# A change to a kernel

A Trainium2 kernel in raw Bass. Each change is traced through the code before it is run; then its result is given, and at the end why.

## The inputs

From the reference program:

~~~python
D_MODEL = 1024
BATCH = 1
SEQ = 256
DEPTH = 2
GRID_W = 64
CTX_LEN = 256
N_MIXERS = 3
MIX_CONV = 0
MIX_ATTN = 1
MIX_MLSTM = 2
NORM_EPS = 1e-6
FFN_HIDDEN = 2816
CONV_WIDTH = 3
ATTN_HEAD_DIM = 128
ATTN_Q_HEADS = D_MODEL // ATTN_HEAD_DIM
ATTN_KV_HEADS = 2
ATTN_GROUP = ATTN_Q_HEADS // ATTN_KV_HEADS
ATTN_Q_DIM = ATTN_Q_HEADS * ATTN_HEAD_DIM
ATTN_KV_DIM = ATTN_KV_HEADS * ATTN_HEAD_DIM
ATTN_QKV_DIM = ATTN_Q_DIM + 2 * ATTN_KV_DIM
Q_BLOCK = 128
ROPE_THETA = 10000.0
MLSTM_HEADS = 4
MLSTM_DV = D_MODEL // MLSTM_HEADS
MLSTM_DK = MLSTM_DV // 2
MLSTM_CHUNK = 64
MLSTM_KD = MLSTM_HEADS * MLSTM_DK
MLSTM_N_GATES = 4 * MLSTM_HEADS
MLSTM_KVG_DIM = MLSTM_KD + D_MODEL + MLSTM_N_GATES
MLSTM_IN_DIM = MLSTM_KVG_DIM + MLSTM_KD + D_MODEL
N_MEM = 256
D_MIX = D_MODEL
SB_HEADS = 8
SB_HEAD_DIM = (D_MIX // 2) // SB_HEADS
SB_WIDTH = SB_HEADS * SB_HEAD_DIM
SB_BLOCK = 128
RET_HEADS = 4
RET_HEAD_DIM = (D_MIX // 2) // RET_HEADS
RET_WIDTH = RET_HEADS * RET_HEAD_DIM
def setup_inputs(seed=0):
    out = dict(first_inputs(seed))
    for name, value in second_inputs(seed + 1).items():
        if name != "x":
            out[name + "_2"] = value
    return out
def setup_inputs(seed=0):
    import zlib
    import numpy as np
    out = dict(_drawn_inputs(seed))
    spreads = {}
    factors = {'attn_q_g': 6.551,
     'attn_k_g': 6.704,
     'mix_norm_2': 3.548,
     'sb_norm_2': 4.801,
     'ret_norm_2': 5.603,
     'xa_norm_2': 8.0,
     'mem_norm_2': 7.642,
     'peer_norm_2': 8.139,
     'final_norm_2': 32.161}
    for name, (base, spread) in spreads.items():
        noise = np.random.default_rng([zlib.crc32(name.encode()), seed]).standard_normal(out[name].shape)
        drawn = base * np.exp(spread * noise) if base else spread * noise
        out[name] = jnp.asarray(drawn.astype(out[name].dtype))
    for name, factor in factors.items():
        out[name] = (out[name] * factor).astype(out[name].dtype)
    return out
~~~

## The kernel

This version passes the check below. Parts that the changes do not touch are left out, as marked.

~~~python
from contextlib import ExitStack, contextmanager
import numpy as np
P = 128
D = 1024
KD = D // P
TOK = 256
F = 2816
KF = F // P
SLOTS = 4
MOD_UNITS = 144
MOD_TILE = [3, 0, 4, 5, 1, 6, 2, 7]
MOD_BY_PE, MOD_BY_DVE = (1, 4, 6), (0, 2, 3, 5, 7)
EARLY = 2 * KD
LATE_PAIRS = (MOD_UNITS - EARLY) // 2
# ... lines 15 to 22 left out
HD = 128
QH, KVH = 8, 2
SBH, SBD = 8, 64
RH = 4
XH = 4
PH, PK, NK = 8, 16, 128
SPAN = 384
CTX, LAT = slice(0, TOK), slice(TOK, 2 * TOK)
# ... lines 31 to 46 left out
LAYER_VECS = 40
# ... lines 48 to 64 left out
    def next(self, k=1):
        self.n += k
        return self.at(self.n)
# ... lines 68 to 84 left out
def two_blocks(nc, io):
# ... lines 86 to 90 left out
    with ctx:
        def sb(name, cols, dt=f32):
# ... lines 93 to 105 left out
        layer_vecs = sb("layer_vecs", LAYER_VECS)
# ... lines 107 to 119 left out
            def take(self, name, cols, dt=f32, **dims):
                start, self.at = self.at, self.at + cols
                assert self.at <= self.end, (name, self.at - self.end)
                tile = nc.alloc_sbuf_tensor_at(name, [P, cols], dt, offset=region + 4 * start)[:, :]
                if dims:
                    (k, n), = dims.items()
                    tile = tile.rearrange(f"p ({k} t) -> p {k} t", **{k: n})
                return tile
# ... lines 128 to 134 left out
        def arena(first=0):
            return Area(arena_at + first, arena_cols - first)
# ... lines 137 to 141 left out
        x1 = area.take("x1", KD * 512, k=KD)
        h1 = area.take("h1", KD * 512, k=KD)
        squares1 = h1
# ... lines 145 to 169 left out
        av = area.take("av", 4 * 256, c=4)
        area.at += AHEAD
        ao_hi = area.take("ao_hi", QH * TOK, f32r, k=QH)
        ao_lo = area.take("ao_lo", QH * TOK, f32r, k=QH)
        area = arena()
        x2 = area.take("x2", KD * TOK, k=KD)
        h2 = area.take("h2", KD * TOK, k=KD)
        squares2 = h2
        squares0 = arena(KD * TOK * 3).take("squares0", KD * TOK, k=KD)
        area.at += AHEAD
        mixed_hi = area.take("mixed_hi", KD * TOK, f32r, k=KD)
        mixed_lo = area.take("mixed_lo", KD * TOK, f32r, k=KD)
# ... lines 182 to 192 left out
        stick = area.take("stick", SBH * SPAN)
        decayed = area.take("decayed", RH * SPAN)
        heads_o = area.take("heads_o", 4 * TOK, c=4)
# ... lines 196 to 202 stand in the diff
        x_k = arena(base).take("x_k", KD * TOK, k=KD)
        x_v = arena(z_at).take("x_v", 2 * D, s=2)
        area = arena(z_at + SBH * SPAN)
        x_q = area.take("x_q", KD * TOK, k=KD)
        area.at += AHEAD
        x_o_hi = area.take("x_o_hi", KD * TOK, f32r, k=KD)
        x_o_lo = area.take("x_o_lo", KD * TOK, f32r, k=KD)
        area = arena(base)
# ... lines 211 to 230 left out
        h2_hi = h2_area.take("h2_hi", KD * TOK, f32r, k=KD)
        h2_lo = h2_area.take("h2_lo", KD * TOK, f32r, k=KD)
# ... lines 233 to 260 left out
        after = P * len(MIX_CONSTS)
# ... lines 262 to 266 left out
        ps = [ps_pairs[n // 2][:, n % 2 * 512:(n % 2 + 1) * 512] for n in range(8)]
# ... lines 268 to 272 left out
        def by_halves(tile):
            return tile.rearrange("p (a t) -> p a t", a=2)
        def unpaired(bank):
# ... lines 276 to 283 stand in the diff
        def gain_col(layer, sub, tile, stream):
            c = ((layer * 3 + sub) * KD + tile) * 2 + stream
            return gain[:, c:c + 1]
# ... lines 287 to 291 left out
        unit_used = sem("unit_used")
        for name in [
# ... lines 294 to 299 left out
            "split",
# ... lines 301 to 326 left out
        S = sems
# ... lines 328 to 331 left out
        def _(sp):
# ... lines 333 to 364 left out
            sp.dma_start(x1[:, :, CTX], io["ctx"]).then_inc(x_loaded, 16)
            sp.dma_start(x1[:, :, LAT], io["x"]).then_inc(x_loaded, 16)
# ... lines 367 to 378 left out
            for n in range(4):
# ... lines 380 to 385 left out
                for half in range(2):
                    begun = SLOTS if n == half == 0 else 0
# ... lines 388 to 390 left out
            for layer in range(LAYERS):
# ... lines 392 to 401 left out
                def acts_load(pair, slot, stored=1):
                    if stored:
                        sp.wait_ge(S[f"spilled{slot}"], spilled[slot].next(16 * stored))
                    sp.dma_start(acts_in[:, 2 * slot:2 * slot + 2, :], acts_dram[pair]).then_inc(S[f"acts_back{slot}"], 16)
# ... lines 406 to 423 left out
            for half, ready in enumerate(("left_ready", "right_ready")):
                sp.wait_ge(S[ready], 2)
# ... lines 426 to 454 left out
        def _(pe):
# ... lines 456 to 458 left out
            def take():
                slot = unit.n % SLOTS
                pe.wait_ge(S["low_ready"], unit.next())
                return [part[:, slot * UNIT:(slot + 1) * UNIT] for part in (high, low)]
# ... lines 463 to 466 left out
            def paired3(out, a, b, start, stop, **more):
                return product3(pairs_of(out), a, [in_pairs(part) for part in b], start, stop, **more)
# ... lines 469 to 488 left out
            def pair(hi, lo):
                return lambda k: (hi[:, k, :], lo[:, k, :])
            def pair_rows(hi, lo):
                return lambda k, s: (hi[:, k, s * P:(s + 1) * P], lo[:, k, s * P:(s + 1) * P])
            def wait(name, k=1):
                pe.wait_ge(S[name], T[name].next(k))
# ... lines 495 to 526 left out
            def project_first(outs, rhs, per_tile=1):
                w = [take() for _ in outs]
                def parts(n, k):
                    return [part[:, k * P:(k + 1) * P] for part in w[n]], [in_pairs(part) for part in rhs[n](k)]
                banks = [pairs_of(out) for out in outs]
                for k in range(KD // 2):
                    wait("normed", per_tile)
# ... lines 534 to 537 left out
                    wait("split")
# ... lines 539 to 541 left out
                T["normed"].next(per_tile * (KD - KD // 2))
                for n in range(len(outs)):
                    for k in range(KD // 2, KD):
                        if n == 0:
                            wait("split")
# ... lines 547 to 566 left out
            def down_tiles(cols):
# ... lines 568 to 571 left out
                rhs = pair(up_hi, up_lo) if t == 512 else pair(up3_hi, up3_lo)
                def tile(o, ready=None):
                    wait("residual_added")
                    for k0, nk in DOWN:
                        project(ps[4 + o % 2][:, 0:t], rhs, nk, k0, HALF, ready)
                for o in range(4):
                    tile(o, None if o else hidden_tile)
# ... lines 579 to 587 stand in the diff
            def project_couple(outs, rhs, ready):
                w = [take() for _ in outs]
                def tiles(n, ks):
                    for k in ks:
                        if n == 0:
                            ready(k)
                        mm = paired3(outs[n], [part[:, k * P:(k + 1) * P] for part in w[n]], rhs(k), k == 0, k == KD - 1)
                    return mm
                for n in range(len(outs)):
                    tiles(n, range(KD - 1))
                for n in range(len(outs)):
                    tiles(n, (KD - 1,)).then_inc(unit_used, 1)
            def to_sbuf(n, rhs, t, fresh=False, rows=0, between=None, ready=None):
# ... lines 601 to 607 left out
                for u in range(4 * fresh, n):
                    if u >= 4:
                        pe.wait_ge(S["evacuated"], T["evacuated"].at(first + u - 3))
                    if not ready or u >= 2:
# ... lines 612 to 620 left out
            def scores(items, q, k, nk, keys):
                def score(n):
                    h, qt = items[n]
                    for j in range(nk):
# ... lines 625 to 631 stand in the diff
                    for kt in range(key_tiles):
                        mm = pe.transpose(ps[2 + n % 2][:, kt * P:(kt + 1) * P], probs[:, n % 2, kt * P:(kt + 1) * P], ident)
                    mm.then_inc(S["flipped"], 1)
                def weigh_values(n):
                    h = items[n][0]
                    wait("flip_copied")
                    if n >= 2:
                        wait("split")
                    for o in range(n_out):
                        for kt in range(key_tiles):
                            mm = pe.matmul(ps[4 + n % 2][:, o * P:(o + 1) * P], v(h, o, kt),
                                           probs_t[:, n % 2, kt * P:(kt + 1) * P], start=(kt == 0),
                                           stop=(kt == key_tiles - 1))
                    mm.then_inc(S["pv_ready"], 1)
                count = len(items)
                for n in range(count + 3):
                    if scored <= n < count:
                        score(n)
                    if n >= 3:
# ... lines 651 to 656 stand in the diff
            for s in range(2):
                for half in range(2):
                    col = s * D + half * 512
                    mm = pe.matmul(ps[2 + 2 * s + half][:, :], ones_row, cond_row[:, col:col + 512], start=True, stop=True)
# ... lines 661 to 758 left out
            project_rows([ps[2 + s][:, 0:KVH * HD] for s in range(4)], pair_rows(h1_hi, h1_lo), KVH * HD, between=last_queries)
            T["evacuated"].next(4)
            wait("head_ready", 2)
            items = [(h, qt) for h in range(QH) for qt in range(2)]
            score = scores(items, lambda h, j, qt: q_heads[:, h, qt * P:(qt + 1) * P], lambda h, j: qk[:, 4 + h // 4, :], 1, 512)
# ... lines 764 to 772 stand in the diff
            def layer_sums():
                wait("gathered")
                pe.wait_ge(S["squared"], T["squared"].value())
# ... lines 776 to 780 left out
            for layer in range(LAYERS):
                def tile_scaled(k):
                    wait("normed")
                    wait("split")
                def between_first(u, first):
                    if u == 1:
                        layer_sums()
                    if u == 2:
                        norm_scale(whole, alone=False)
# ... lines 790 to 799 left out
                def memory_keys(c, bank):
                    project(ps[bank][:, 0:TOK], pair(mem_hi, mem_lo))
# ... lines 802 to 805 left out
                def memory_values(half, banks):
                    project_rows([ps[n][:, :] for n in banks], pair_rows(mem_hi, mem_lo), 512)
                    T["evacuated"].next(2)
                wait("mix_loaded", 16)
                for hd in range(SBH):
                    if hd >= 4:
                        wait("z_copied")
                    part = slice(hd % 2 * SBD, (hd % 2 + 1) * SBD)
                    q, k = sb_q[part, hd // 2, :], sb_k[part, hd // 2, :]
# ... lines 815 to 821 stand in the diff
                wait("z_copied", 4)
                for hd in range(SBH):
                    wait("stick_in")
# ... lines 825 to 895 left out
                out_tiles(pair(mixed_hi, mixed_lo), TOK, gained=True)
                items = [(hd, qt) for hd in range(XH) for qt in range(2)]
                score = scores(items, lambda hd, j, qt: x_q[:, 2 * hd + j, qt * P:(qt + 1) * P],
                               lambda hd, j: x_k[:, 2 * hd + j, :], 2, TOK)
                def between_queries(u, first):
                    if u == 4:
                        norm_sums(squares2, whole, alone=False)
                    if u >= 5:
                        pe.wait_ge(S["evacuated"], T["evacuated"].at(first + u))
# ... lines 905 to 913 stand in the diff
                for u in range(4):
                    for c in query_tiles(u):
                        if c == 15:
                            wait("tile_low", KD)
                        if c >= 4:
                            pe.wait_ge(S["split"], T["split"].at(split + c - 3))
# ... lines 920 to 923 left out
                    if u == 0:
                        norm_sums(squares2, whole, alone=False)
                    pe.wait_ge(S["split"], T["split"].at(split + 4 * u + 4))
# ... lines 927 to 1008 left out
        def _(act):
            T = tallies()
            all_t = list(T.values())
            def wait(name, k=1):
                act.wait_ge(S[name], T[name].next(k))
# ... lines 1014 to 1034 left out
            def residual_squares(x, sq, cols, units, table=True, gained=None):
                if table:
                    act.preload_act_table_set("sqrt_and_others")
                for o in range(KD):
                    first = x is x1 and o == KD - 1
                    used(units - first)
                    T["residual_added"].next()
                    act.wait_ge(S["residual_added"], T["residual_added"].value(2))
                    if gained:
                        hi, gain_at = gained
                        act.activation(hi[:, o, :], x[:, o, :], ACT.Copy, scale=gain_at(o))                            .then_inc(S["normed"], 1)
                    square(x, sq, o, cols, ps[7][:, TOK:2 * TOK] if sq is squares2 else None)
# ... lines 1047 to 1051 left out
            def shift(layer, sub, streams):
                wait("vectors_ready")
                for k in range(KD):
                    for cols, stream in streams:
                        wait("scaled")
# ... lines 1057 to 1066 stand in the diff
            def late_load(slot, pair):
                act.wait_ge(S["late_used"], T["late_used"].value(1))
                act.dma_start(late_raw[:, slot * 2 * UNIT:(slot + 1) * 2 * UNIT], io["mod_late"][pair])\
                    .then_inc(S[f"late_full{slot}"], 16)
            def activate_tiles(n, func, t, late=None, last=False):
                def tile(f, pair):
                    wait("unit_used")
                    wait("product_ready")
                    act.activation(by_halves(act_out[:, f % 2, 0:t]), unpaired(ps[f % 2][:, 0:t]), func).then_inc(S["activated"], 1)
                    if pair is not None:
                        late_load((late + f + 1) % 2, pair + 1)
# ... lines 1078 to 1086 left out
            def to_sbuf(outs, func=ACT.Copy, first=0):
                for u, out in enumerate(outs, first):
                    wait("unit_used")
                    act.activation(by_halves(out), unpaired(ps[u % 4][:, 0:out.shape[-1]]), func).then_inc(S["evacuated"], 1)
                    refill()
            def rows_to_sbuf(outs, units, bank=0):
                used(units)
                for s, out in enumerate(outs):
                    act.activation(out, ps[bank + s][:, 0:out.shape[-1]], ACT.Copy).then_inc(S["evacuated"], 1)
            def softmax_heads(items, scale, keys, out, n_out, ahead=None):
                def flip(n):
                    wait("flipped")
                    act.activation(probs_t[:, n % 2, 0:keys], ps[2 + n % 2][:, 0:keys], ACT.Copy)\
                        .then_inc(S["flip_copied"], 1)
                def result(n):
                    wait("pv_ready")
                    act.activation(out(*items[n]), ps[4 + n % 2][:, 0:n_out * P].rearrange("p (o t) -> p o t", o=n_out),
                                   ACT.Copy).then_inc(S["o_copied"], 1)
                def exponentials(n):
                    wait("max_ready")
                    act.activation(probs[:, n % 2, 0:keys], score_bank(n)[:, 0:keys], ACT.Exp,
                                   bias=stats[:, 2 + n % 2:3 + n % 2], scale=scale(n),
                                   accum_out=stats[:, 4 + n % 2:5 + n % 2]).then_inc(S["exp_ready"], 1)
                count = len(items)
                if ahead:
                    exponentials(0)
                    ahead()
                for n in range(count + 3):
                    if n >= 3:
                        result(n - 3)
                    if 2 <= n < count + 2:
                        flip(n - 2)
                    if n < count and not (ahead and n == 0):
                        exponentials(n)
# ... lines 1121 to 1130 left out
            act.activation(sum_row, ps[7][0:1, :], ACT.Copy).then_inc(S["row_kept"], 1)
# ... lines 1132 to 1137 left out
            two, one = [(CTX, 1), (LAT, 0)], [(LAT, 0)]
# ... lines 1139 to 1161 left out
            def heads_to_sbuf(parts, first):
                for u, (out, squared) in enumerate(parts):
# ... lines 1164 to 1166 left out
                    act.activation(by_halves(squared), bank, ACT.Square).then_inc(S["evacuated"], 1)
# ... lines 1168 to 1180 left out
            for s in range(4):
                act.activation(av[:, s, :], ps[2 + s][:, 0:KVH * HD], ACT.Copy).then_inc(S["evacuated"], 1)
            T["evacuated"].next(14)
            softmax_heads([(h, qt) for h in range(QH) for qt in range(2)], lambda n: head_inverse[:, 8 + n:9 + n], 512,
                          lambda h, qt: ao_hi[:, h:h + 1, qt * P:(qt + 1) * P], 1)
            residual_squares(x1, squares1, LAT, 1)
            act.wait_ge(loaded, 32)
            ffn(1, 2, LAT, one, (None, None), x2, squares0, (h2_hi, lambda k: vecs2[:, k:k + 1]))
            whole = slice(0, TOK)
            for layer in range(LAYERS):
                used(2)
                roots(whole)
                act.dma_start(mem_raw, io["mem"]).then_inc(S["mem_loaded"], 16)
                act.dma_start(tables_m, io["tables_m"]).then_inc(S["mix_loaded"], 16)
                used(6)
                wait("mem_loaded", 16)
                squares(mem_raw, mem_squares, whole, ps[7][:, TOK:2 * TOK])
# ... lines 1198 to 1204 stand in the diff
                    used(1)
                    wait("evacuated")
                    act.activation(r_g[:, c, :], r_g[:, c, :], ACT.Silu).then_inc(S["gate_ready"], 1)
                act.preload_act_table_set("natural_log_exp_and_others")
                for hd in range(SBH):
                    wait("z_ready")
                    act.activation(z[:, hd * SPAN:(hd + 1) * SPAN], ps[hd % 4][:, 0:SPAN], ACT.Copy, scale=SBD ** -0.5)\
                        .then_inc(S["z_copied"], 1)
                for half in range(2):
                    wait("z_copied", 4)
                    part = slice(half * 4 * SPAN, (half + 1) * 4 * SPAN)
                    act.activation(soft[:, part], z[:, part], ACT.Abs).then_inc(S["act_step"], 1)
                    wait("act_step")
                    act.activation(soft[:, part], soft[:, part], ACT.Exp, scale=-1.0).then_inc(S["act_step"], 1)
                    wait("act_step")
                    act.activation(soft[:, part], soft[:, part], ACT.Ln, bias=1.0).then_inc(S["soft_ready"], 1)
                def memory_keys(c, bank):
                    wait("unit_used")
                    act.activation(by_halves(x_k[:, c, :]), unpaired(ps[bank][:, 0:TOK]), ACT.Copy).then_inc(S["evacuated"], 1)
# ... lines 1224 to 1231 left out
                for hd in range(SBH):
                    wait("stick_arg")
                    part = stick[:, hd * SPAN:(hd + 1) * SPAN]
                    act.activation(part, part, ACT.Relu, scale=-1.0).then_inc(S["act_step"], 1)
                    wait("act_step")
                    act.activation(part, part, ACT.Exp, scale=-1.0).then_inc(S["stick_exp"], 1)
# ... lines 1238 to 1267 left out
                residual_squares(x2, squares2, whole, 1, table=False, gained=(h2_hi, layer_gain(16)))
                to_sbuf([x_q[:, c, :] for c in range(5)])
                roots(whole)
# ... lines 1271 to 1273 left out
                def last_queries():
                    wait("unit_used")
                    act.activation(by_halves(x_q[:, KD - 1, :]), unpaired(ps[(KD - 1) % 4][:, 0:TOK]), ACT.Copy)\
                        .then_inc(S["evacuated"], 1)
                    refill()
                softmax_heads([(hd, qt) for hd in range(XH) for qt in range(2)], lambda n: query_scale[:, n % 2:n % 2 + 1], TOK,
                              lambda hd, qt: x_o_hi[:, 2 * hd:2 * hd + 2, qt * P:(qt + 1) * P], 2, last_queries)
                residual_squares(x2, squares2, whole, 1, gained=(mixed_hi, layer_gain(32)))
# ... lines 1282 to 1288 stand in the diff
                        wait("unit_used")
                        act.activation(by_halves(p_q_hi[:, c, :]), unpaired(ps[c % 4][:, 0:TOK]), ACT.Copy)\
                            .then_inc(S["evacuated"], 1)
# ... lines 1292 to 1295 left out
                    if u == 0:
                        roots(whole)
                        wait("key_scale")
                    wait("unit_used")
                    for s in range(2):
                        act.activation(scores[:, s, 4 * u:4 * u + 4, :],
                                       ps[key_bank(u) + s][:, :].rearrange("p (c k) -> p c k", c=4), ACT.Copy,
# ... lines 1303 to 1314 left out
                def spill(j, pair):
                    act.wait_ge(S["gelu_done"], T["gelu_done"].value())
                    act.dma_start(acts_dram[pair], acts_out[:, j % 4 - 1:j % 4 + 1, :]).then_inc(S[f"spilled{j // 2 % 2}"], 16)
# ... lines 1318 to 1333 left out
                for a, out in ((2, gates_of), (0, picked[:, 1, :]), (1, picked[:, 0, :])):
                    wait("choice_flipped")
                    act.activation(out, ps[4 + a][:, 0:TOK], ACT.Copy).then_inc(S["picked_ready"], 1)
                def keep_spread(g, first):
                    wait("spread")
                    sums = ps_pairs[1 + g % 2][:, :].rearrange("p (q n a) -> p a n q", q=SPREAD, a=2)
                    act.activation(weight_of[:, :, bass.ds(first, SPREAD)], sums[:, 0], ACT.Copy).then_inc(S["spread_kept"], 1)
# ... lines 1341 to 1353 left out
                act.dma_start(x2, x2_dram).then_inc(S["x2_back"], 16)
# ... lines 1355 to 1366 left out
                act.activation(y_rows[:, 1, 0:512], ps[6][:, :], ACT.Copy).then_inc(S["rows_copied"], 1)
                refill()
                for b in range(4):
                    T["residual_added"].next()
                    act.wait_ge(S["residual_added"], T["residual_added"].value(2))
                    for k in (2 * b, 2 * b + 1):
                        act.activation(h2_hi[:, k, :], x2[:, k, :], ACT.Copy,
                                       scale=vecs2[:, LAYER_VECS + k:LAYER_VECS + k + 1])\
                            .then_inc(S["normed"], 1)
# ... lines 1376 to 1395 left out
        def _(dve):
            T = tallies()
            all_t = list(T.values())
            def wait(name, k=1):
                dve.wait_ge(S[name], T[name].next(k))
# ... lines 1401 to 1410 left out
            def norm(x, h, cols, gains, done, split=None, inverted=False, last_low=False, kept_low=False):
# ... lines 1412 to 1416 left out
                for k in range(KD):
                    if last_low and k == 1:
                        low_parts(1)
                    for c, g in gains(k):
                        dve.scalar_tensor_tensor(out=h[:, k, c], in0=x[:, k, c], scalar=g,
                                                 in1=ps[7][:, c.start - cols.start:c.stop - cols.start],
                                                 op0=ALU.mult, op1=ALU.mult).then_inc(S[done], 1)
# ... lines 1424 to 1427 left out
            def gather(sq, k, cols, part=None):
                wait("squared")
                if 1 <= k < KD - 1:
                    settle()
                    old = sq[:, 0, cols] if part is None else part
# ... lines 1433 to 1437 left out
            def lower(lo, whole, hi):
                return dve.tensor_tensor(lo, whole, hi.bitcast(f32), ALU.subtract)
            def low_parts(units):
                for _ in range(units):
# ... lines 1442 to 1444 left out
                    lower(low[:, col], raw[:, col], high[:, col]).then_inc(S["low_ready"], 1)
            def product_tiles(n, t, split=True, late=None):
# ... lines 1447 to 1451 left out
                def products(f, j):
                    wait("unit_used", 2)
                    wait("activated")
                    a, b = by_halves(act_out[:, f % 2, 0:t]), unpaired(ps[2 + f % 2][:, 0:t])
                    if not split:
                        dve.tensor_tensor(by_halves(conv_in[:, j, :]), a, b, ALU.mult).then_inc(S["product_ready"], 1)
                        return
                    hi, lo = (up_hi, up_lo) if t == 512 else (up3_hi, up3_lo)
                    mark(dve.tensor_tensor(by_halves(hi[:, j, :]), a, b, ALU.mult))
                    mark(dve.tensor_tensor(by_halves(product[:, f % 2, 0:t]), a, b, ALU.mult))
                    settle()
                    lower(lo[:, j, :], product[:, f % 2, 0:t], hi[:, j, :]).then_inc(S["product_ready"], 1)
                is_late = late is not None
                with repeat(dve, n // 4, all_t, {"unit_used": 8, "activated": 4, "dve_step": 8 * split + 4 * is_late,
                                                 "high_ready": 8, "late_full0": 32 * is_late, "late_full1": 32 * is_late,
                                                 "late_used": 16 * is_late}) as i:
                    for f in range(4):
# ... lines 1469 to 1482 stand in the diff
            def add_down(layer, sub, streams):
                with repeat(dve, KD // 4, all_t, {"unit_used": 8, "high_ready": 8}) as i:
                    for o in range(4):
                        wait("unit_used", 2)
                        add_tile(o % 2, i * 4 + o, layer, sub, streams)
                        low_parts(2)
            def add_down_late(layer, sub, streams):
                pair = LATE_PAIRS - 1
                for o in range(KD):
                    wait("unit_used", 2)
                    add_tile(o % 2, o, layer, sub, streams)
                    low_parts(2)
                    if o == 0:
                        late_begin(pair % 2)
                    if 1 <= o <= 4:
                        late_sum(pair % 2, (o - 1) // 2, (o - 1) % 2)
                    if o == 5:
                        late_end(pair)
            def lower_gained(k, x, parts, scale):
# ... lines 1502 to 1513 stand in the diff
                        dve.wait_ge(S["residual_added"], T["residual_added"].value(o + 3))
                        lower_gained(o, x[:, o, :], gained, vecs2[:, o:o + 1])
                    if not gained or o == KD - 1:
                        low_parts(units - (then is not None and o == KD - 1))
                    gather(sq, o, cols if x is x1 else slice(0, TOK))
# ... lines 1519 to 1528 left out
            def late_end(pair):
                dve.wait_ge(S["late_used"], T["late_used"].value(1))
                c = pair * 4 + 2 * EARLY
                mark(dve.tensor_tensor(mod[:, bass.ds(c, 4)], mod_sums[:, 0, 0:4], vecs[:, bass.ds(c + V_MODB, 4)], ALU.add))
                settle()
            def late_sums(slot, pair):
                late_begin(slot)
                for u in range(2):
# ... lines 1537 to 1546 stand in the diff
                    wait("normed")
                    dve.scalar_tensor_tensor(out=by_halves(parts[1][:, o, :]), in0=total,
                                             scalar=layer_vecs[:, first + o:first + o + 1],
                                             in1=by_halves(parts[0][:, o, :].bitcast(f32)), op0=ALU.mult, op1=ALU.subtract)\
                        .then_inc(S["split"], 1)
                    if o:
                        gather(squares2, o - 1, whole, ps[7][:, TOK:2 * TOK])
                gather(squares2, KD - 1, whole)
                own_residual(KD)
            def softmax_heads(count, scale, keys, parts, n_out):
                def top_of(n):
                    wait("score_ready")
                    mark(dve.tensor_reduce(stats[:, n % 2:n % 2 + 1], score_bank(n)[:, 0:keys], AX.X, ALU.max, negate=True))
                    settle()
                    dve.tensor_scalar(stats[:, 2 + n % 2:3 + n % 2], stats[:, n % 2:n % 2 + 1], scale(n), None, ALU.mult)\
                        .then_inc(S["max_ready"], 1)
                def lower_result(n):
                    wait("o_copied")
                    hi, lo = parts(n)
                    lower(lo, ps[4 + n % 2][:, 0:n_out * P].rearrange("p (o t) -> p o t", o=n_out), hi)\
                        .then_inc(S["split"], 1)
                def normalise(n):
                    wait("exp_ready")
                    mark(dve.reciprocal(stats[:, 6 + n % 2:7 + n % 2], stats[:, 4 + n % 2:5 + n % 2]))
                    settle()
                    dve.tensor_scalar(probs[:, n % 2, 0:keys], probs[:, n % 2, 0:keys], stats[:, 6 + n % 2:7 + n % 2],
                                      None, ALU.mult).then_inc(S["prob_ready"], 1)
                for n in range(count + 3):
                    if n < count:
                        top_of(n)
                    if 1 <= n <= count:
                        normalise(n - 1)
                    if n >= 3:
                        lower_result(n - 3)
# ... lines 1581 to 1589 left out
            for half in range(2):
                c = 16 * half
                units = list(enumerate(MOD_BY_DVE))
# ... lines 1593 to 1630 left out
            two, one = [(CTX, 1), (LAT, 0)], [(LAT, 0)]
            def modulated(layer, sub, cols, streams, **first):
                def split(k):
                    for c, stream in streams:
                        wait("normed")
                        hi, lo = (h1_hi[:, k, c], h1_lo[:, k, c]) if len(streams) == 2 else (h3_hi[:, k, :], h3_lo[:, k, :])
                        ins = dve.scalar_tensor_tensor(out=lo, in0=h1[:, k, c], scalar=mod_col(layer, sub, 0, k, stream),
                                                       in1=hi.bitcast(f32), op0=ALU.add, op1=ALU.subtract)
                    ins.then_inc(S["split"], 1)
# ... lines 1640 to 1681 left out
            for k in range(KD):
# ... lines 1683 to 1686 left out
                lower(up_lo[:, k, :], conv_in[:, k, :], up_hi[:, k, :]).then_inc(S["conv_done"], 1)
# ... lines 1688 to 1701 left out
            def turn_queries(c, bank):
                part, tmp = q_heads[:, 2 * c:2 * c + 2, :], with_sin[:, c % 2]
# ... lines 1704 to 1708 left out
                dve.tensor_tensor(part, part, tmp, ALU.add).then_inc(S["head_ready"], 1)
            def turn_keys(bank):
                part, tmp = qk[:, 4:6, LAT], qk_squares[:, 4, :].rearrange("p (g t) -> p g t", g=2)
# ... lines 1712 to 1715 left out
                dve.tensor_tensor(part, part, tmp, ALU.add).then_inc(S["head_ready"], 1)
# ... lines 1717 to 1737 left out
            mark(dve.tensor_scalar(head_inverse[:, 8:24], head_inverse[:, 8:24], HD ** -0.5, None, ALU.mult))
            settle()
            low_parts(1)
            T["unit_used"].next(12)
            softmax_heads(16, lambda n: head_inverse[:, 8 + n:9 + n], 512, lambda n: [part[:, n // 2:n // 2 + 1, n % 2 * P:(n % 2 + 1) * P]
# ... lines 1743 to 1749 stand in the diff
            whole = slice(0, TOK)
            def plain(x, parts, first, h=h2):
                def split(k):
                    wait("normed")
                    lower(parts[1][:, k, :], h[:, k, :], parts[0][:, k, :]).then_inc(S["split"], 1)
                T["scaled"].next(KD)
                norm(x, h, whole, lambda k: [(whole, layer_vecs[:, first + k:first + k + 1])], "scaled", split)
            for layer in range(LAYERS):
                mark(dve.tensor_copy(layer_vecs[:, :], vecs2[:, layer * LAYER_VECS:(layer + 1) * LAYER_VECS]))
# ... lines 1759 to 1789 left out
                for k in range(KD):
                    gather(mem_squares, k, whole, ps[7][:, TOK:2 * TOK])
# ... lines 1792 to 1800 left out
                for c in range(4, 8):
                    turned_tile(c)
                wait("scale_ready")
# ... lines 1804 to 1816 stand in the diff
                T["squared"].next(2)
                T["unit_used"].next(16)
                wait("z_copied", SBH)
# ... lines 1820 to 1823 left out
                for half in range(2):
                    wait("soft_ready")
                    part = slice(half * 4 * SPAN, (half + 1) * 4 * SPAN)
                    mark(dve.scalar_tensor_tensor(out=soft[:, part], in0=stick[:, part], scalar=-1.0, in1=soft[:, part],
# ... lines 1828 to 1875 left out
                for rounded in (True, False):
                    for c in range(4):
                        mark(dve.tensor_tensor(mixed_hi[:, 4 + c, :] if rounded else in_bank(ret_banks, c),
                                               in_bank(ret_banks, c), r_g[:, c, :], ALU.mult))
                settle()
                for c in range(4):
                    ins = lower(mixed_lo[:, 4 + c, :], in_bank(ret_banks, c), mixed_hi[:, 4 + c, :])
                ins.then_inc(S["mixed_ready"], 1)
                add_gained((h2_hi, h2_lo), 16)
                wait("rooted")
                mark(dve.reciprocal(query_scale, roots_of[:, 0:2]))
                settle()
                mark(dve.tensor_scalar(query_scale, query_scale, 256 ** -0.5, None, ALU.mult))
                settle()
# ... lines 1890 to 1896 stand in the diff
                T["evacuated"].next(24)
                def split_query(c):
                    dve.wait_ge(S["evacuated"], T["evacuated"].at(evacuated + tile_out(c)))
                    lower(by_halves(p_q_lo[:, c, :]), unpaired(ps[c % 4][:, 0:TOK]), by_halves(p_q_hi[:, c, :]))\
# ... lines 1901 to 1907 stand in the diff
                        for c in (between or {}).get(next(step), ()):
                            split_query(c)
                        settle()
# ... lines 1911 to 1936 left out
                for c in range(4, 8):
                    split_query(c)
                    if c > 4:
                        tile_low(2 * c - 10)
# ... lines 1941 to 1947 stand in the diff
                tile_low(7)
                T["tile_low"].next(2)
                T["scaled"].next(KD)
# ... lines 1951 to 1960 left out
                halves_p, half_i = [part.rearrange("p (g a k) -> p g a k", a=2, k=PK) for part in (top_p, top_f)]
# ... lines 1962 to 1988 left out
                total = stats[:, 16:32]
# ... lines 1990 to 2032 left out
                def weigh(m, j):
# ... lines 2034 to 2039 left out
                    lower(weighed_lo[:, b, :], weighed[:, b, :], weighed_hi[:, b, :]).then_inc(S["weighted"], 1)
# ... lines 2041 to 2070 left out
                for b in range(4):
                    wait("rows_flipped")
                    dve.tensor_tensor(x2[:, 2 * b:2 * b + 2, :], ps[b][:, :].rearrange("p (k t) -> p k t", k=2),
                                      x2[:, 2 * b:2 * b + 2, :], ALU.add).then_inc(S["residual_added"], 1)
# ... lines 2075 to 2117 left out
def constant_columns():
    i = np.arange(P)
    one = {
# ... lines 2121 to 2239 left out
~~~

## The check

Each version is built for the chip and then run in the instruction-level simulator with its race detector on. The run must end, and the outputs must be finite and agree with the reference within bounds. A version can fail by a data race, a semaphore race, a deadlock, NaN or inf, wrong values, a read of memory that it has not written, or a refusal by the build. The simulator fills memory that was never written with NaN and refuses most reads of bytes that still belong to an earlier tile.

## Change 1, to the kernel above

~~~diff
--- before.py
+++ after.py
@@ -196,7 +196,6 @@
         turned = area.take("turned", 4 * 512)
         tables_m = area.take("tables_m", MIX_COLS)
         mem_raw = arena(KD * TOK * 2).take("mem_raw", KD * TOK, k=KD)
-        mem = arena(KD * TOK * 3).take("mem", KD * TOK, k=KD)
         mem_squares = turned.rearrange("p (k t) -> p k t", k=KD)
         mem_hi = Area(acts_at, ACTS).take("mem_hi", KD * TOK, f32r, k=KD)
         mem_lo = Area(0, HOT).take("mem_lo", KD * TOK, f32r, k=KD)
@@ -276,8 +275,12 @@
             return bank.rearrange("p (t a) -> p a t", a=2)
         def key_bank(u):
             return 6 if u == 3 else 4
+        def scaled_tile_of(k):
+            return ps[6 + k % 2][:, k % 2 * TOK:(k % 2 + 1) * TOK]
         def score_bank(n):
             return ps[(0, 1, 6)[n % 3]]
+        def first_out(count):
+            return score_bank(count - 3), score_bank(count - 2)
         def mod_col(layer, sub, kind, tile, stream, n=1):
             c = ((layer * 9 + sub * 3 + kind) * KD + tile) * 2 + stream
             return mod[:, c:c + n]
@@ -579,9 +582,24 @@
                 with repeat(pe, KD // 4 - 1, all_t, {"unit_used": 8, "residual_added": 4}):
                     for o in range(4):
                         tile(o)
-            def out_tiles(rhs, n, ready=None, gained=False):
+            def first_tiles(rhs, banks):
+                w, done = {}, {0: 0, 1: 0}
+                def part(o, n=KD):
+                    if o not in w:
+                        w[o] = take()
+                    tiles = range(done[o], min(done[o] + n, KD))
+                    done[o] = tiles.stop
+                    for k in tiles:
+                        mm = paired3(banks[o][:, 0:TOK], [part[:, k * P:(k + 1) * P] for part in w[o]], rhs(k), k == 0,
+                                     k == KD - 1)
+                    return mm
+                return part
+            def out_tiles(rhs, n, ready=None, gained=False, begun=None):
                 for o in range(KD):
                     wait("residual_added")
+                    if begun and o < 2:
+                        begun(o).then_inc(unit_used, 1)
+                        continue
                     if gained and o >= 2:
                         pe.wait_ge(S["split"], T["split"].value(o - 1))
                     project(ps[4 + o % 2][:, 0:n], rhs, ready=None if o else ready)
@@ -625,7 +643,7 @@
                         mm = pe.matmul(score_bank(n)[:, 0:keys], q(h, j, qt), k(h, j), start=(j == 0), stop=(j == nk - 1))
                     mm.then_inc(S["score_ready"], 1)
                 return score
-            def softmax_heads(items, score, scored, v, n_out, keys):
+            def softmax_heads(items, score, scored, v, n_out, keys, begun, begin):
                 key_tiles = keys // P
                 def flip(n):
                     wait("prob_ready")
@@ -651,6 +669,8 @@
                         weigh_values(n - 3)
                     if 2 <= n < count + 2:
                         flip(n - 2)
+                    for o, tiles in begin.get(n - count, ()):
+                        begun(o, tiles)
                 wait("split", 2)
             wait("ones_ready")
             pe.wait_ge(cond_loaded, 32)
@@ -764,9 +784,11 @@
             for n in range(2):
                 score(n)
             pe.wait_ge(S["evacuated"], T["evacuated"].value())
+            begun = first_tiles(pair(ao_hi, ao_lo), first_out(len(items)))
             softmax_heads(items, score, 2,
-                          lambda h, o, kt: av[:, kt, h // 4 * HD:(h // 4 + 1) * HD], 1, 512)
-            out_tiles(pair(ao_hi, ao_lo), TOK)
+                          lambda h, o, kt: av[:, kt, h // 4 * HD:(h // 4 + 1) * HD], 1, 512,
+                          begun, {-1: [(0, 3)], 0: [(0, 3)], 1: [(1, 3)], 2: [(1, 3)]})
+            out_tiles(pair(ao_hi, ao_lo), TOK, begun=begun)
             ffn(LAT)
             whole = slice(0, TOK)
             T["squared"].next(KD)
@@ -815,7 +837,7 @@
                     pe.matmul(ps[hd % 4][:, 0:TOK], k[:, 0:P], q, start=True, stop=True)
                     pe.matmul(ps[hd % 4][:, TOK:SPAN], k[:, P:TOK], q[:, P:TOK], start=True, stop=True)\
                         .then_inc(S["z_ready"], 1)
-                wait("split", KD)
+                wait("tile_low", KD)
                 T["normed"].next(KD)
                 for c in range(3):
                     memory_keys(c, 4 + c)
@@ -905,9 +927,11 @@
                         score(u - 5)
                 to_sbuf(8, h, TOK, between=between_queries, ready=tile_scaled)
                 pe.wait_ge(S["evacuated"], T["evacuated"].value())
+                begun = first_tiles(pair(x_o_hi, x_o_lo), first_out(len(items)))
                 softmax_heads(items, score, 3,
-                              lambda hd, o, kt: x_v[:, kt, (2 * hd + o) * P:(2 * hd + o + 1) * P], 2, TOK)
-                out_tiles(pair(x_o_hi, x_o_lo), TOK, gained=True)
+                              lambda hd, o, kt: x_v[:, kt, (2 * hd + o) * P:(2 * hd + o + 1) * P], 2, TOK,
+                              begun, {-1: [(0, 2)], 0: [(0, 2)], 1: [(1, 2)], 2: [(1, 2), (0, 2)]})
+                out_tiles(pair(x_o_hi, x_o_lo), TOK, gained=True, begun=begun)
                 scaled_x = pair(mixed_hi, mixed_lo)
                 pe.wait_ge(S["evacuated"], T["evacuated"].value())
                 evacuated, split = T["evacuated"].n, T["split"].n + KD
@@ -1057,10 +1081,10 @@
                         out = h1_hi[:, k, cols] if len(streams) == 2 else h3_hi[:, k, :]
                         act.activation(out, h1[:, k, cols], ACT.Identity,
                                        bias=mod_col(layer, sub, 0, k, stream)).then_inc(S["normed"], 1)
-            def high_of(hi, whole=h2):
+            def high_of(hi, whole):
                 for k in range(KD):
                     wait("scaled")
-                    act.activation(hi[:, k, :], whole[:, k, :], ACT.Copy).then_inc(S["normed"], 1)
+                    act.activation(hi[:, k, :], whole(k), ACT.Copy).then_inc(S["normed"], 1)
             def down_units(n):
                 with repeat(act, n // 8, all_t, {"unit_used": 8}):
                     used(8)
@@ -1198,7 +1222,7 @@
                 used(4)
                 roots(whole)
                 used(8)
-                high_of(mem_hi, mem)
+                high_of(mem_hi, scaled_tile_of)
                 used(4)
                 T["evacuated"].next(20)
                 for c in range(4):
@@ -1282,7 +1306,7 @@
                 act.dma_start(x2_dram, x2).then_inc(S["x2_stored"], 16)
                 def tile_high(k):
                     wait("scaled")
-                    act.activation(h2_hi[:, k, :], ps[6 + k % 2][:, k % 2 * TOK:(k % 2 + 1) * TOK], ACT.Copy)\
+                    act.activation(h2_hi[:, k, :], scaled_tile_of(k), ACT.Copy)\
                         .then_inc(S["tile_high"], 1)
                 for u in range(4):
                     for c in query_tiles(u):
@@ -1469,14 +1493,14 @@
                         tile(f, i * 4 + f)
                 for f in range(n % 4):
                     tile(f, n // 4 * 4 + f)
-            def add_tile(o, j, layer, sub, streams, x=x1):
+            def add_tile(o, j, layer, sub, streams, x=x1, banks=ps[4:6]):
                 for n, (c, stream) in enumerate(streams):
                     col = ((layer * 9 + sub * 3 + 2) * KD) * 2 + stream
                     out, old = x1[:, j, c] if x is x1 else x[:, j, :], x1[:, j, c]
                     if len(streams) == 2:
                         bank = unpaired(ps[4 + o][:, :])[:, n, :]
                     else:
-                        bank, out, old = unpaired(ps[4 + o][:, 0:TOK]), by_halves(out), by_halves(old)
+                        bank, out, old = unpaired(banks[o][:, 0:TOK]), by_halves(out), by_halves(old)
                     ins = dve.scalar_tensor_tensor(out=out, in0=bank, scalar=mod[:, bass.ds(j * 2 + col, 1)], in1=old,
                                                    op0=ALU.mult, op1=ALU.add)
                 ins.then_inc(S["residual_added"], 1)
@@ -1502,12 +1526,12 @@
                 wait("normed")
                 dve.scalar_tensor_tensor(out=parts[1][:, k, :], in0=x, scalar=scale, in1=parts[0][:, k, :].bitcast(f32),
                                          op0=ALU.mult, op1=ALU.subtract).then_inc(S["split"], 1)
-            def add_last(layer, sub, cols, streams, units, x=x1, sq=squares1, gained=None, then=None):
+            def add_last(layer, sub, cols, streams, units, x=x1, sq=squares1, gained=None, then=None, first=ps[4:6]):
                 for o in range(KD):
                     if then and o == KD - 1:
                         make_gain(*then)
                     wait("unit_used", units)
-                    add_tile(o % 2, o, layer, sub, streams, x)
+                    add_tile(o % 2, o, layer, sub, streams, x, first if o < 2 else ps[4:6])
                     if gained and o < KD - 1:
                         low_parts(units)
                     if gained:
@@ -1537,10 +1561,10 @@
                     for stream in range(2):
                         late_sum(slot, u, stream)
                 late_end(pair)
-            def add_gained(parts, first):
+            def add_gained(parts, first, begun=ps[4:6]):
                 for o in range(KD):
                     wait("unit_used")
-                    total = unpaired(ps[4 + o % 2][:, 0:TOK])
+                    total = unpaired((begun if o < 2 else ps[4:6])[o % 2][:, 0:TOK])
                     mark(dve.tensor_tensor(total, total, by_halves(x2[:, o, :]), ALU.add))
                     settle()
                     dve.tensor_copy(by_halves(x2[:, o, :]), total).then_inc(S["residual_added"], 1)
@@ -1743,7 +1767,7 @@
                                                           for part in (ao_hi, ao_lo)], 1)
             T["evacuated"].next(14)
             T["head_summed"].next(2)
-            add_last(1, 1, LAT, one, 1, then=(1, 2))
+            add_last(1, 1, LAT, one, 1, then=(1, 2), first=first_out(16))
             own_residual(KD)
             ffn(1, 2, LAT, one, (None, None), x2, squares0, (h2_hi, h2_lo), kept_low=True)
             assert T["high_ready"].n == UNITS_1 + SLOTS
@@ -1804,13 +1828,16 @@
                 T["scaled"].next(KD)
                 def mem_low(k):
                     wait("normed")
-                    lower(mem_lo[:, k, :], mem[:, k, :], mem_hi[:, k, :]).then_inc(S["split"], 1)
+                    lower(mem_lo[:, k, :], scaled_tile_of(k), mem_hi[:, k, :]).then_inc(S["tile_low"], 1)
                 for k in range(KD):
-                    dve.scalar_tensor_tensor(out=mem[:, k, :], in0=mem_raw[:, k, :], scalar=layer_vecs[:, 24 + k:25 + k],
+                    if k >= 2:
+                        wait("tile_low")
+                    dve.scalar_tensor_tensor(out=scaled_tile_of(k), in0=mem_raw[:, k, :], scalar=layer_vecs[:, 24 + k:25 + k],
                                              in1=ps[7][:, 0:TOK], op0=ALU.mult, op1=ALU.mult).then_inc(S["scaled"], 1)
                     if k:
                         mem_low(k - 1)
                 mem_low(KD - 1)
+                T["tile_low"].next(2)
                 scaled_rows([r_v[:, s, :] for s in range(2)], 4)
                 for c in range(4):
                     scaled_tile(r_g[:, c, :], c)
@@ -1890,7 +1917,7 @@
                 T["unit_used"].next(8)
                 softmax_heads(8, lambda n: query_scale[:, n % 2:n % 2 + 1], TOK, lambda n: [part[:, n // 2 * 2:n // 2 * 2 + 2, n % 2 * P:(n % 2 + 1) * P]
                                                               for part in (x_o_hi, x_o_lo)], 2)
-                add_gained((mixed_hi, mixed_lo), 32)
+                add_gained((mixed_hi, mixed_lo), 32, first_out(8))
                 T["evacuated"].next(24 + 20)
                 T["unit_used"].next(20)
                 evacuated = T["evacuated"].n
@@ -1901,7 +1928,7 @@
                         .then_inc(S["split"], 1)
                 def tile_low(k):
                     wait("tile_high")
-                    lower(h2_lo[:, k, :], ps[6 + k % 2][:, k % 2 * TOK:(k % 2 + 1) * TOK], h2_hi[:, k, :]).then_inc(S["tile_low"], 1)
+                    lower(h2_lo[:, k, :], scaled_tile_of(k), h2_hi[:, k, :]).then_inc(S["tile_low"], 1)
                 def best_16(values, src, where, groups, between=None):
                     step = iter(range(5))
                     def end():
@@ -1941,7 +1968,7 @@
                         tile_low(2 * c - 9)
                         wait("tile_low", 2)
                     for k in range(2 * c - 8, 2 * c - 6):
-                        dve.scalar_tensor_tensor(out=ps[6 + k % 2][:, k % 2 * TOK:(k % 2 + 1) * TOK], in0=x2[:, k, :],
+                        dve.scalar_tensor_tensor(out=scaled_tile_of(k), in0=x2[:, k, :],
                                                  scalar=layer_vecs[:, 32 + k:33 + k], in1=ps[7][:, 0:TOK],
                                                  op0=ALU.mult, op1=ALU.mult).then_inc(S["scaled"], 1)
                 tile_low(6)
~~~

### Trace

1. Hunks in order.
- `mem` loses its SBUF tile.
- `scaled_tile_of(k)` names ps[6][:, 0:256] for even k and ps[7][:, 256:512] for odd k. `first_out` picks two score banks.
- `first_tiles`, and `begun` in `out_tiles`, start the first two output tiles inside the PE softmax. Both softmax calls gain schedules.
- The PE memory wait moves from `split` to `tile_low`.
- `high_of` takes a callable. ACT's `tile_high` and DVE's `tile_low` are only renamed.
- `add_tile`, `add_last` and `add_gained` take banks for o < 2.
- The memory scaling writes PSUM, with `tile_low` waits from k = 2.

2. Which banks does the 16-item call use? `score_bank(13)` has 13 % 3 = 1, so ps[1]. `score_bank(14)` has 14 % 3 = 2, so ps[6]. DVE receives `first_out(16)`, the same pair. For 8 items, `score_bank(5)` is ps[6] and `score_bank(6)` is ps[0], and `add_gained` gets `first_out(8)`. Producer and consumer agree.

3. Is ps[1] free when the 16-item call first writes it? Key -1 runs at n = 15, after `flip(13)`. That flip waits for `prob_ready` of item 13, which follows `exp_ready` of item 13, so ACT and DVE have both finished that bank. Item 15 scores into ps[0]. Tile 1 starts at n = 17 in ps[6], item 14's bank, and `flip(14)` was issued at n = 16 after its wait. Both banks are drained of readers.

4. Are the right-hand sides written? In `weigh_values(n)` the wait on `split` from n = 2 covers item n - 2.
- n = 15: `weigh_values(12)` covers item 10. k = 0..2 needs heads 0..2, items 0..5.
- n = 16: item 11 is covered. k = 3..5 needs items up to 11, which is exact.
- n = 17: tile 1 takes k = 0..2.
- n = 18: item 13 is covered, and k = 3..5 is fine.
- `wait("split", 2)` then covers items 14 and 15, and `begun(o)` does k = 6, 7 for both tiles.

Each tile sees k = 0 with start and k = 7 with stop exactly once.

5. The 8-item call has head hd feeding k = 2hd and 2hd + 1.
- n = 7: `weigh_values(4)` covers item 2. k = 0, 1 needs items 0, 1. The write goes to ps[6], item 5's bank, after `flip(5)`.
- n = 8: item 3 is covered, and k = 2, 3 needs exactly items 2, 3.
- n = 9: tile 1 opens in ps[0], item 6's bank, after `flip(6)` at n = 8, with k = 0, 1.
- n = 10: item 5 is covered. Tile 1 takes k = 2, 3 and tile 0 takes k = 4, 5, which needs items 4, 5.

The finish gives tile 0 k = 6, 7 and tile 1 k = 4..7. The two open accumulation groups sit in different banks, so neither start flag clears the other's written-bits (the Trainium skill, PSUM page, clears a whole bank per quadrant). No other matmul touches those banks meanwhile: flips use ps[2], ps[3] and values use ps[4], ps[5].

6. Could the early `take()` deadlock? Two units are held before any `unit_used`, with SLOTS = 4. ACT refills the last query slot in `last_queries`, after `exponentials(0)` and well before n = 7. In block one, DVE runs `low_parts(1)` before its softmax. If the weights keep the four-slot lead, both units are ready. The lines that establish that lead are partly left out. Unit order remains 0 then 1, matching the increments `begun(o).then_inc(unit_used, 1)`. No cycle appears in the printed lines.

7. Consumers of the moved tiles: `add_last` passes `first if o < 2 else ps[4:6]`, and `add_tile` indexes `banks[o]` with o % 2, giving ps[1] then ps[6]. `add_gained` writes `total` back in place as fp32, one PSUM tensor input beside SBUF x2, which is legal. For o = 2 PE writes ps[4], whose last reader was item 14 or 6, ordered by the final `split` waits. For o = 4 `T["split"].value(o - 1)` covers tile 2's split. Later, ps[0] is reused by the c = 0 peer query. The o = 7 wait already covers tile 1's split, so that reuse is ordered.

8. Memory scaling by hand.
- k = 0: DVE writes ps[6] left and reads ps[7] left.
- k = 1: DVE writes ps[7] right while ACT may read ps[6]. Then `mem_low(0)` waits for `normed` 1.
- k = 2: `wait("tile_low")` reaches 1, so tile 0 has no reader left and ps[6] may be overwritten.
- k = 3: `tile_low` at 2 implies `mem_low(1)`, which waited for ACT's second `normed`. ps[7] right is free, and ACT can only be on ps[6].
- k = 7: `tile_low` at 6 frees tile 5.

No bytes are overwritten early. The two tensor inputs of the scaling are not both PSUM: in0 is `mem_raw` in SBUF. `lower` reads one PSUM input and one SBUF input.

9. Bank sharing is still open. At k = 2 DVE reads ps[7][:, 0:256] as in1, while ACT may still be reading tile 1 in ps[7][:, 256:512]. DVE waits for `normed` 2 only afterwards, in `mem_low(1)`. k = 4 and k = 6 repeat this. The Trainium skill's PSUM page counts read against read on one bank and quadrant as a collision on silicon. The peer code avoids this overlap because `tile_low(2 * c - 9)` precedes its next even tile. No byte has a writer in this pair, so it is a race only if the detector counts two reads. The printed text does not settle that, and this remains the serious doubt.

10. Does PE touch ps[6] or ps[7] during this stretch? The first three `memory_keys` calls use banks 4, 5, 6 but come after `wait("tile_low", KD)`, when all eight lows are done. The z scores use ps[0..3], and `scaled_rows` reads from bank 4 for two rows. PE's lines 790 to 799 are left out, so an occupant of ps[6] there cannot be checked. The right half of ps[7] held the gathered memory squares, consumed before `scale_ready`.

11. Counts: DVE waits on `tile_low` six times and then does `next(2)`, totalling 8. PE adds 8, and the later peer waits start from 8 on both. PE no longer counts those eight in `split`, and DVE no longer adds them. ACT's `high_of` still increments `normed` eight times, and PE's `T["normed"].next(KD)` stands. The printed call of `high_of` passes the new argument; any other caller is unseen.

12. Weighing: the early output tiles close through the `split` waits and the flips, with exact margins at items 11 and 3. The riskiest new access is ps[6]/ps[7] as memory scratch. Its overwrites close through `if k >= 2: wait("tile_low")`. What remains is the unordered pair of reads in bank 7, which would be a bank conflict only under a strict detector. The forecast is a pass, with that conflict as the main alternative.

Verdict before the run: it passes the check (chance of passing: 64 in 100).

### Result

The version failed with a data race.

~~~text
PsumBankConflict: PSUM bank conflict (core 0): DVE READ(bank3) and the earlier Activation READ(bank3) both use PSUM bank 7, partitions 0-31, and nothing orders them: the earlier instruction is Activation instruction #790 and engine DVE is only synchronized with Activation instructions through #789.
Prior Instruction I-19596 : ACT Activation wait:S[scaled]>=90 out=[dt.float32r@mem_hi_96_set+256:[[2048, 128], [1, 256]]] in=[dt.float32@bank3_set+768:[[1024, 128], [1, 256]], 0, 1, 0] func=ActivationFunctionType.Copy  update:S[normed]++1
Current Instruction I-25793 : DVE TensorScalarPtr wait:S[tile_low]>=1 out=[dt.float32@bank3_set:[[1024, 128], [1, 256]]] in=[dt.float32@mem_raw_95_set+512:[[2048, 128], [1, 256]], dt.float32@layer_vecs_set+26:[[40, 128], [1, 1]], dt.float32@bank3_set+512:[[1024, 128], [1, 256]]] op0=AluOpType.mult reverse0=False op1=AluOpType.mult reverse1=False apply_transpose=False is_tensor_scalar_addr=False is_scalar_tensor_tensor=True is_tensor_tensor_scan=False negate_second_output=False  update:S[scaled]++1
~~~

## Trying a fix

Step 9 found this: ACT #790 reads tile 1 at `bank3_set+768` while DVE's tile 2 scaling (`mem_raw` +512, `layer_vecs` +26) reads `bank3_set+512`. `S[tile_low]>=1` covers tile 0 only. `mem_low(k - 1)`, which waits for `normed`, must precede each even tile.

~~~diff
--- before.py
+++ after.py
@@ -1831,9 +1831,11 @@
                     lower(mem_lo[:, k, :], scaled_tile_of(k), mem_hi[:, k, :]).then_inc(S["tile_low"], 1)
                 for k in range(KD):
+                    if k and k % 2 == 0:
+                        mem_low(k - 1)
                     if k >= 2:
                         wait("tile_low")
                     dve.scalar_tensor_tensor(out=scaled_tile_of(k), in0=mem_raw[:, k, :], scalar=layer_vecs[:, 24 + k:25 + k],
                                              in1=ps[7][:, 0:TOK], op0=ALU.mult, op1=ALU.mult).then_inc(S["scaled"], 1)
-                    if k:
+                    if k % 2:
                         mem_low(k - 1)
                 mem_low(KD - 1)
~~~

Before tiles 2, 4 and 6 DVE now knows that ACT has left bank 7, and odd tiles overlap ACT only in bank 6. Lows still run 0 to 7 once each; the six `tile_low` waits keep their counts, and no cycle arises since ACT needs only the preceding `scaled`. A later conflict around the early output tiles may have been hidden. Chance of passing: 85 in 100.

The patched version passed the check.

The run confirms that the order closes the conflict and that nothing later in the check fails; the patched version was not run on a chip. The patch cures the fault. It gives up the overlap of ACT's copies of tiles 1, 3 and 5 with DVE's scaling of tiles 2, 4 and 6. "must precede each even tile" is too wide: tile 0 has no predecessor, and the wait for `normed` alone is what must come first.

## Why change 1 failed

The deciding rule comes from the message and from the Trainium skill's PSUM page: two engines that use one bank and quadrant with nothing to order them conflict, reads against reads included, even at disjoint columns. Before the change `mem` lay in SBUF, so ACT's copy did not touch `ps[7]`. The page measured such read pairs raising `PSUM_COLLISION` and returning wrong data, so a chip run whose reads overlap would be harmed.

The trace in hindsight. Step 9 found the exact pair and called it the serious doubt, but did not count it as a failure: "No byte has a writer in this pair, so it is a race only if the detector counts two reads." It treated the question as unsettled by the text. The check names data races in its list of failures, and the PSUM page, which step 9 itself cites, counts read against read on one bank and quadrant as a collision. The check does not spell out how its detector treats two reads, but a pair that the chip's rule forbids should have moved the forecast to a failure.

Step 12 carried the error on, ranking this as an alternative to a pass under "a strict detector". It also called the memory scratch in `ps[6]`/`ps[7]` the riskiest new access, its overwrites closed by `if k >= 2: wait("tile_low")`. That line protects the bytes of the reused tile; at k = 2, 4 and 6 it does not order the read of the left half of `ps[7]` as `in1` against ACT's read of the right half. Step 8's byte analysis is right, and so is step 9's contrast with the peer code, where `tile_low(2 * c - 9)` comes before the next even tile; the patched version takes that order.

To carry over. When a scratch tile moves from SBUF into a PSUM bank, check every access by two engines to that bank by bank and quadrant, other columns and read against read included, and find what orders each pair.
